# A change to a kernel

A Trainium2 kernel in Tile. Each change is traced through the code before it is run; then its result is given, and at the end why.

## The inputs

From the reference program:

~~~python
D_MODEL = 1024
BATCH = 1
SEQ = 2048
DEPTH = 1
MIX_WIDTH = D_MODEL
GLA_WIDTH = MIX_WIDTH // 2
GLA_HEADS = 4
GLA_DV = GLA_WIDTH // GLA_HEADS
GLA_DK = GLA_DV // 2
GLA_KEY_WIDTH = GLA_HEADS * GLA_DK
GATE_RANK = 16
GATE_TAU = 16.0
CHUNK = 64
FNET_WIDTH = MIX_WIDTH - GLA_WIDTH
FNET_GROUPS = 4
FNET_GDIM = FNET_WIDTH // FNET_GROUPS
LN_EPS = 1e-5
RMS_EPS = 1e-6
DEEPNORM_ALPHA = (2.0 * DEPTH) ** 0.25
DEEPNORM_BETA = (8.0 * DEPTH) ** -0.25
_SPLITS = [GLA_KEY_WIDTH,
           GLA_KEY_WIDTH,
           GLA_WIDTH,
           GATE_RANK,
           GATE_RANK,
           GLA_WIDTH,
           FNET_WIDTH,
           FNET_WIDTH]
IN_WIDTH = sum(_SPLITS)
_OFFSETS = list(np.cumsum(_SPLITS)[:-1])
kernel_name = "hybrid_gla_fnet_deepnorm_encoder"
_drawn_inputs = setup_inputs
def setup_inputs(seed: int = 0) -> dict:
    key = jax.random.key(seed)
    ks = jax.random.split(key, 12)
    x = jax.random.normal(ks[0], (BATCH, SEQ, D_MODEL), jnp.float32)
    w_in = jax.random.normal(ks[1], (DEPTH, D_MODEL, IN_WIDTH), jnp.float32) * D_MODEL ** -0.5
    v0, v1 = 2 * GLA_KEY_WIDTH, 2 * GLA_KEY_WIDTH + GLA_WIDTH
    w_in = w_in.at[:, :, v0:v1].multiply(DEEPNORM_BETA)
    w_gate_up_fwd = jax.random.normal(ks[2], (DEPTH, GATE_RANK, GLA_KEY_WIDTH), jnp.float32) * GATE_RANK ** -0.5
    b_gate_fwd = jax.random.normal(ks[3], (DEPTH, GLA_KEY_WIDTH), jnp.float32) * 0.1
    w_gate_up_bwd = jax.random.normal(ks[4], (DEPTH, GATE_RANK, GLA_KEY_WIDTH), jnp.float32) * GATE_RANK ** -0.5
    b_gate_bwd = jax.random.normal(ks[5], (DEPTH, GLA_KEY_WIDTH), jnp.float32) * 0.1
    gla_norm_g = 1.0 + 0.02 * jax.random.normal(ks[6], (DEPTH, GLA_WIDTH), jnp.float32)
    w_fnet = jax.random.normal(ks[7], (DEPTH, FNET_GROUPS, FNET_GDIM, FNET_GDIM), jnp.float32) * FNET_GDIM ** -0.5
    w_out = jax.random.normal(ks[8], (DEPTH, MIX_WIDTH, D_MODEL), jnp.float32) * (MIX_WIDTH ** -0.5 * DEEPNORM_BETA)
    ln_g = 1.0 + 0.02 * jax.random.normal(ks[9], (DEPTH, D_MODEL), jnp.float32)
    ln_b = 0.02 * jax.random.normal(ks[10], (DEPTH, D_MODEL), jnp.float32)
    return {"x": x, "w_in": w_in, "w_gate_up_fwd": w_gate_up_fwd, "b_gate_fwd": b_gate_fwd,
            "w_gate_up_bwd": w_gate_up_bwd, "b_gate_bwd": b_gate_bwd, "gla_norm_g": gla_norm_g,
            "w_fnet": w_fnet, "w_out": w_out, "ln_g": ln_g, "ln_b": ln_b}
def setup_inputs(seed=0):
    import zlib
    import numpy as np
    out = dict(_drawn_inputs(seed))
    spreads = {}
    factors = {'w_gate_up_fwd': 4.062,
     'b_gate_fwd': 8.0,
     'w_gate_up_bwd': 3.977,
     'b_gate_bwd': 8.0,
     'gla_norm_g': 8.0,
     'ln_g': 2.85,
     'ln_b': 2.921}
    for name, (base, spread) in spreads.items():
        noise = np.random.default_rng([zlib.crc32(name.encode()), seed]).standard_normal(out[name].shape)
        drawn = base * np.exp(spread * noise) if base else spread * noise
        out[name] = __import__('jax').numpy.asarray(drawn.astype(out[name].dtype))
    for name, factor in factors.items():
        out[name] = (out[name] * factor).astype(out[name].dtype)
    return out
~~~

## The kernel

This version passes the check below. Parts that the changes do not touch are left out, as marked.

~~~python
import math
from contextlib import ExitStack
import numpy as np
import concourse.bass as bass
import concourse.tile as tile
from concourse import mybir
F32 = mybir.dt.float32
F32R = mybir.dt.float32r
BF16 = mybir.dt.bfloat16
U8 = mybir.dt.uint8
I32 = mybir.dt.int32
AF = mybir.ActivationFunctionType
# ... lines 13 to 15 left out
P = 128
SEQ = 2048
DM = 1024
KB = DM // P
BLK = 256
NBLK = SEQ // BLK
NCH = SEQ // P
H = 4
TAU = 16.0
ALPHA = 2.0 ** 0.25
# ... lines 26 to 33 stand in the diff
    def __init__(self, tc, ctx, a):
        self.tc, self.nc, self.ctx, self.a = tc, tc.nc, ctx, a
    def pool(self, name, bufs=1, space=None, ctx=None):
        kw = {} if space is None else {"space": space}
        return (ctx or self.ctx).enter_context(self.tc.tile_pool(name=name, bufs=bufs, **kw))
    def split(self, hi, lo, src, lo_eng=None, hi_eng=None):
        nc = self.nc
        if hi_eng is None:
            nc.scalar.copy(out=hi, in_=src)
        else:
            hi_eng.tensor_copy(out=hi, in_=src)
        (lo_eng or nc.vector).tensor_tensor(out=lo, in0=src, in1=f32(hi), op=ALU.subtract)
    def load_w(self, tag, src, nkb, cols, eng=None):
        nc = self.nc
        w = self.wpool.tile([P, 2, nkb, cols], F32R, name=tag + "_w", tag=tag)
        for k in range(nkb):
            for c in range(0, cols, 512):
                cs = slice(c, c + 512)
                raw = self.xpool.tile([P, 512], F32, name="wraw", tag="wraw", bufs=4)
# ... lines 53 to 74 stand in the diff
        for hf in range(2):
            raw = self.xpool.tile([P, 4, BLK], F32, name="xraw", tag="xraw", bufs=2)
            nc.sync.dma_start(out=raw, in_=self.a["xt"][b, :, 4 * hf:4 * hf + 4, :])
            t = self.xpool.tile([P, 2, 4, BLK], F32R, name="xhl", tag="xhl", bufs=4)
            self.split(t[:, 0], t[:, 1], raw, lo_eng)
            halves.append(t)
        return halves
    def proj_t(self, ps, xh, w, c0):
        for k in range(KB):
            x = xh[k // 4]
            for i, (s, m) in enumerate(((0, 0), (0, 1), (1, 0))):
                self.nc.tensor.matmul(ps, w[:, s, k, c0:c0 + P], x[:, m, k % 4, :],
                                      start=(k == 0 and i == 0), stop=(k == KB - 1 and i == 2))
    def proj_n(self, ps, xh, w, t, c0, cols, ks=range(KB)):
        for k in ks:
            x = xh[k // 4]
            for i, (s, m) in enumerate(((0, 0), (0, 1), (1, 0))):
                self.nc.tensor.matmul(ps, x[:, s, k % 4, t * P:(t + 1) * P], w[:, m, k, c0:c0 + cols],
                                      start=(k == 0 and i == 0), stop=(k == KB - 1 and i == 2))
    def ps(self, tag, shape, bufs):
        return self.psum.tile(shape, F32, name=tag, tag=tag, bufs=bufs)
    def mm(self, shape):
        return self.ps("mm", shape, 4)
    def pa(self, shape):
        return self.ps("pa", shape, 2)
    def pg(self, shape):
        return self.ps("pg", shape, 2)
    def run(self):
        nc, a = self.nc, self.a
        self.const = self.pool("const")
# ... lines 105 to 111 stand in the diff
        self.q_d = [d.tile([P, 4, BLK], F32, name=f"q_d{b}") for b in range(NBLK)]
        self.oi_d = [d.tile([P, 2, 512], F32, name=f"oi_d{b}") for b in range(NBLK)]
        with ExitStack() as ctx:
            self.open_main(ctx)
            with ExitStack() as fctx:
                self.fpool = self.pool("pf", ctx=fctx)
                self.phase1()
                self.phase2()
            self.phase3()
            self.phase4()
        self.general()
    def open_main(self, ctx):
        self.mctx = ctx
        self.wpool = self.pool("wts", ctx=ctx)
# ... lines 126 to 214 stand in the diff
                nc.gpsimd.tensor_tensor(out=eo[:, 8:16], in0=u[:, 0:8], in1=u[:, 8:16], op=ALU.subtract)
                yield
                bb = u
                r = math.sqrt(0.5)
# ... lines 219 to 224 left out
                ADD, SUB = ALU.add, ALU.subtract
# ... lines 226 to 263 left out
                stt(BI(7), W2, c1, UA, SUB)
                stt(BI(3), W3, c1, UB)
# ... lines 266 to 272 stand in the diff
                        src = b4[:, :, 0:8:7, :]
# ... lines 274 to 279 stand in the diff
                m = len(ks)
                yp = self.pa([P, 2, 256])
                for i, k1 in enumerate(ks):
# ... lines 283 to 290 left out
                    seq = [(sl, off, s, mv) for sl, off in parts for s, mv in ((0, 0), (0, 1), (1, 0))]
# ... lines 292 to 296 left out
            def mixdown(g, ks, yhl, yv):
                gs = slice(g * P, (g + 1) * P)
                n = len(ks)
                if ks[0] == 0:
# ... lines 301 to 307 stand in the diff
                pq = []
# ... lines 309 to 315 stand in the diff
                nc.scalar.copy(out=qs[:, 0:n], in_=pq[0][:, 0:n])
                k0 = ks[0]
                nc.vector.tensor_tensor(out=yv[:, k0:k0 + n, :], in0=pq[1][:, 0:n], in1=qs[:, 0:n], op=ALU.add)
                nc.vector.tensor_tensor(out=yv[:, 16 - k0:16 - k0 - n:-1, ::-1], in0=pq[1][:, 0:n],
                                        in1=qs[:, 0:n], op=ALU.subtract)
            def gate_f(g, yf):
                for b in range(NBLK):
                    zf = fp.tile([P, BLK], F32, name="zfl", tag="zfl", bufs=3)
                    nc.sync.dma_start(out=zf, in_=self.zf_d[b][:, g, :])
                    yb = yf[:, b * BLK:(b + 1) * BLK]
                    nc.gpsimd.tensor_tensor(out=yb, in0=yb, in1=zf, op=ALU.mult)
                    if b % 2:
# ... lines 328 to 337 stand in the diff
                    nb = []
                    nf = fft(g + 1, nb) if g < 3 else iter(())
                    yf = fp.tile([P, SEQ], F32, name="yf", tag="yf", bufs=2)
                    yv = yf.rearrange("p (k r) -> p r k", r=16)
                    for ks in ((1, 2), (3, 4), (5, 6), (7,), (0, 8)):
                        yhl = stage2(g, bt, ks)
# ... lines 344 to 354 left out
                    bt = nb
                pend()
                yield
            def zg_all():
                for b in range(NBLK):
                    yield from zg_block(b)
            ga, gb = zg_all(), fnet_pe()
            def wvg_load():
# ... lines 363 to 373 stand in the diff
                    yield
                    if k >= 3:
                        raw, hi, lo = raws[k - 3]
                        with self.tc.issue_after(self.last_silu.ins):
# ... lines 378 to 380 left out
            la, lb, step = True, True, 0
            while la or lb:
                if step >= 18:
# ... lines 384 to 390 stand in the diff
            for _ in gw:
                pass
    def phase3(self):
        nc, a = self.nc, self.a
        V = nc.vector
        S = self.wpool.tile([P, NCH, 512], F32, name="S", tag="wC")
        self.S = S
# ... lines 398 to 402 left out
        alpha = self.const.tile([P, NCH, 4], F32, name="alpha")
        self.cend, self.cst, self.alpha = cend, cst, alpha
        ident, mf, mb, wg = self.ident, self.mf, self.mb, self.wg
        with self.tc.issue_after(self.last_silu.ins):
# ... lines 407 to 422 stand in the diff
                V.tensor_copy(out=rn[:, t, 64:96], in_=rn[:, t, 0:32])
                V.tensor_tensor(out=rn[:, t, 32:64].bitcast(F32R), in0=sl, in1=rn[:, t, 0:32], op=ALU.subtract)
            state = {}
            def pw_part(xh, t, blk):
# ... lines 427 to 436 left out
            def gates(b, blk):
# ... lines 438 to 441 left out
                for t in range(2):
                    nc.tensor.transpose(tp[0:96, t], rn[:, t], ident)
                nc.scalar.copy(out=R[0:96], in_=tp[0:96].rearrange("p t j -> p (t j)"))
# ... lines 445 to 451 stand in the diff
                    gi = g[:, 2 * i:2 * i + 2]
                    nc.scalar.activation(out=gi, in_=z, func=AF.Abs)
                    with self.tc.issue_after(self.preload.ins):
                        nc.scalar.activation(out=gi, in_=gi, func=AF.Exp, scale=-1.0)
# ... lines 456 to 461 left out
                V.tensor_tensor_scan(out=c2[0:64], data0=r2[0:64], data1=g2[0:64], initial=0.0,
                                     op0=ALU.mult, op1=ALU.add)
                V.tensor_tensor_scan(out=c2[64:128, ::-1], data0=r2[64:128, ::-1], data1=g2[64:128, ::-1], initial=0.0,
                                     op0=ALU.mult, op1=ALU.add)
# ... lines 466 to 471 stand in the diff
                V.tensor_copy(out=cmid[:, cs_], in_=cv[:, :, :, MID])
                V.tensor_copy(out=cend[0:64, cs_], in_=gv[0:64, :, :, P - 1])
# ... lines 474 to 477 left out
                nc.scalar.activation(out=eq, in_=g, func=AF.Exp, scale=1.0 / TAU)
                nc.scalar.activation(out=g, in_=g, func=AF.Exp, scale=-1.0 / TAU)
                blk["eq"], blk["ek"] = eq, g
            def scaled(o, e, ps):
# ... lines 482 to 494 stand in the diff
                ts_ = slice(t * P, (t + 1) * P)
                af = self.pa([P, 4, P])
# ... lines 497 to 503 stand in the diff
                    nc.tensor.transpose(kt[:, h], k[:, h, ts_], ident)
                at = gp.tile([P, 4, P], F32, name="at", tag="at", bufs=2)
                V.tensor_tensor(out=at, in0=af, in1=mf.rearrange("p (o i) -> p o i", o=1).broadcast_to([P, 4, P]), op=ALU.mult)
                V.copy_predicated(at.rearrange("p h i -> p (h i)"), mb, ab.rearrange("p h i -> p (h i)"))
                ks = gp.tile([P, 4, P], F32, name="ks", tag="ks", bufs=2)
                nc.scalar.copy(out=ks, in_=kt)
                blk["at"], blk["ks"] = at, ks
            def gla_b(b, t, blk):
                n = 2 * b + t
                at, ks, v = blk["at"], blk["ks"], blk["v"][t]
# ... lines 514 to 526 left out
            def alphas(b):
                n0, n1 = 2 * b, 2 * b + 1
                lo = max(n0 - 1, 0)
# ... lines 530 to 536 left out
            for b in range(NBLK):
                xh = self.load_x(b)
                rn = gp.tile([P, 2, 96], F32, name="rn", tag="rn", bufs=2)
                blk = {"v": [], "rn": rn}
                pw_part(xh, 0, blk)
                if prev:
# ... lines 543 to 548 stand in the diff
                alphas(b)
# ... lines 550 to 556 stand in the diff
                    self.chain_f(2 * b - 2, 2 * b)
                if b > 0:
# ... lines 559 to 566 stand in the diff
                if 0 < b < NBLK - 1:
                    pv_part(xh, 1, blk)
                prev = blk
            b = NBLK
            self.p4_start(prev)
# ... lines 572 to 578 stand in the diff
        V, nc = self.nc.vector, self.nc
        fl = gp.tile([P, NCH * 4], F32, name="fl")
        V.scalar_tensor_tensor(out=fl, in0=self.cend.rearrange("p n h -> p (n h)"), scalar=-1.0,
                               in1=self.cst.rearrange("p n h -> p (n h)"), op0=ALU.mult, op1=ALU.max)
        fm = gp.tile([P, 2], F32, name="fm")
        V.tensor_reduce(out=fm[:, 0:1], in_=fl, axis=mybir.AxisListType.X, op=ALU.max)
        V.tensor_scalar(out=fm[:, 1:2], in0=fm[:, 0:1], scalar1=LIMIT * TAU, scalar2=None, op0=ALU.is_gt)
        fs = self.pg([1, 1])
        one = gp.tile([P, 1], F32, name="fone")
# ... lines 588 to 590 left out
        V.tensor_copy(out=self.flag, in_=fs)
# ... lines 592 to 598 left out
        self.head = {n: self.p4_head(n) for n in (NCH - 1, NCH - 2)}
# ... lines 600 to 603 left out
        mf = d["mf"] = self.xpool.tile([P, 4, BLK], F32, name="mf4", tag="xraw", bufs=2)
# ... lines 605 to 610 left out
    def general(self):
        reg = self.nc.values_load(self.flag[0:1, 0:1], min_val=0, max_val=P)
        with self.tc.If(reg > 0):
            with ExitStack() as ctx:
                gp = self.pool("gen", ctx=ctx)
                for h in range(H):
                    self.general_head(gp, h)
            with ExitStack() as ctx:
                self.open_main(ctx)
# ... lines 620 to 625 stand in the diff
        nc, a = self.nc, self.a
        V = nc.vector
        wq = gp.tile([P, KB, 2, 64], F32, name="gwq", tag="gwq")
        wk = gp.tile([P, KB, 2, 64], F32, name="gwk", tag="gwk")
        wv = gp.tile([P, KB, P], F32, name="gwv", tag="gwv")
        wl = gp.tile([P, KB, 32], F32, name="gwl", tag="gwl")
        wz = gp.tile([33, P], F32, name="gwz", tag="gwz")
# ... lines 633 to 639 left out
        one = gp.tile([P, 1], F32, name="gone", tag="gone")
# ... lines 641 to 669 left out
            s = gp.tile([P, SEQ], F32, name="gs", tag="gs")
# ... lines 671 to 688 left out
    def chain_step(self, dst, src, n, dr):
        ds = slice(64 * dr, 64 * dr + 64)
        S = self.S
        E = self.nc.gpsimd
        E.tensor_tensor(out=S[ds, dst], in0=S[ds, dst], in1=S[ds, src], op=ALU.add)
        d3 = S[ds, dst].rearrange("p (h v) -> p h v", h=4)
        al = self.alpha[ds, n].rearrange("p (h o) -> p h o", o=1).broadcast_to([64, 4, P])
        E.tensor_tensor(out=d3, in0=d3, in1=al, op=ALU.mult)
    def chain_f(self, n0, n1):
        for n in range(max(n0 - 1, 0), min(n1 - 1, NCH - 1)):
            if n + 1 < NCH:
                self.chain_step(n + 1, n, n, 0)
    def p4_head(self, n):
        t = n % 2
# ... lines 703 to 718 stand in the diff
        V = nc.vector
        with ExitStack() as ctx:
            p4 = self.pool("p4", ctx=ctx)
            lng = p4.tile([P, DM], F32, name="lng")
# ... lines 723 to 731 left out
            def prep(n):
# ... lines 733 to 742 left out
                xr = p4.tile([P, DM], F32, name="xr", tag="xr", bufs=2)
# ... lines 744 to 761 left out
            def norm(c):
                ms = self.pg([P, 512])
                nc.tensor.matmul(ms, ones, c["shl"][:, 0], start=True, stop=False)
                nc.tensor.matmul(ms, ones, c["shl"][:, 1], start=False, stop=True)
                rs, o, zg, mix = c["sq"], c["o"], c["zg"], c["mix"]
                nc.scalar.activation(out=rs, in_=ms, func=AF.Ln, bias=e1[:, 0:1], scale=1.0)
                nc.scalar.activation(out=rs, in_=rs, func=AF.Exp, scale=-0.5)
                V.tensor_tensor(out=o, in0=o, in1=rs, op=ALU.mult)
                o3 = o.rearrange("p (h j) -> p h j", h=4)
                zgm[c["n"]] = nc.gpsimd.tensor_tensor(out=zg, in0=o3, in1=zg, op=ALU.mult)
                self.split(mix[:, 0, 0:4], mix[:, 1, 0:4], zg)
# ... lines 773 to 785 stand in the diff
                if n == 0:
                    for hf in range(2):
                        hs = slice(hf * 512, hf * 512 + 512)
                        V.scalar_tensor_tensor(out=r[:, hs], in0=r[:, hs], scalar=mv[:, 0:1], in1=lng[:, hs],
                                               op0=ALU.subtract, op1=ALU.mult)
                        V.scalar_tensor_tensor(out=r[:, hs], in0=r[:, hs], scalar=mv[:, 2:3], in1=lnb[:, hs],
                                               op0=ALU.mult, op1=ALU.add)
                        nc.sync.dma_start(out=a["out"][n * P:(n + 1) * P, hs], in_=r[:, hs])
                    return
                nc.scalar.activation(out=r, in_=r, func=AF.Identity, bias=mv[:, 3:4], scale=mv[:, 2:3])
# ... lines 796 to 814 stand in the diff
    f = lambda n: np.asarray(inp[n])
    x = f("x")[0]
# ... lines 817 to 827 left out
    wg = np.zeros((97, 4, 2, 64), np.float32)
# ... lines 829 to 859 left out
~~~

## The check

Each version is built for the chip and then run in the instruction-level simulator with its race detector on. The run must end, and the outputs must be finite and agree with the reference within bounds. A version can fail by a data race, a semaphore race, a deadlock, NaN or inf, wrong values, a read of memory that it has not written, or a refusal by the build. The simulator fills memory that was never written with NaN and refuses most reads of bytes that still belong to an earlier tile. Tile gives a tile its slot at its first write; tiles of one tag take their slots in the order in which the code first writes them, while other ready work may be reordered; a deadlock over slots is found when the kernel is built.

## Change 1, to the kernel above

~~~diff
--- before.py
+++ after.py
@@ -26,8 +26,11 @@
 LN_EPS = 1e-5
 RMS_EPS64 = 64e-6
 MID = 63
+WARM = 0
 LIMIT = 28.0
-CAP = math.exp(LIMIT + 1.0)
+NS = 6
+AT = (9, 5, 3, 1)
+CAP = (LIMIT + 1.0) * TAU
 def f32(ap):
     return ap.bitcast(F32)
 class Kern:
@@ -53,22 +56,6 @@
                 nc.sync.dma_start(out=raw, in_=src[:, k, cs])
                 self.split(w[:, 0, k, cs], w[:, 1, k, cs], raw, eng, eng)
         return w
-    def load_first(self):
-        nc, a = self.nc, self.a
-        w = self.wpool.tile([P, 2, KB, 512], F32R, name="wA_w", tag="wA")
-        halves = []
-        for hf in range(2):
-            xr = self.xpool.tile([P, 4, BLK], F32, name="xraw", tag="xraw", bufs=2)
-            t = self.xpool.tile([P, 2, 4, BLK], F32R, name="xhl", tag="xhl", bufs=4)
-            halves.append(t)
-            for k in range(4):
-                kb = 4 * hf + k
-                nc.sync.dma_start(out=xr[:, k], in_=a["xt"][0, :, kb, :])
-                wr = self.xpool.tile([P, 512], F32, name="wraw", tag="wraw", bufs=4)
-                nc.sync.dma_start(out=wr, in_=a["w_u"][:, kb, :])
-                self.split(t[:, 0, k], t[:, 1, k], xr[:, k])
-                self.split(w[:, 0, kb], w[:, 1, kb], wr)
-        return halves, w
     def load_x(self, b, lo_eng=None):
         nc = self.nc
         halves = []
@@ -105,7 +92,7 @@
         self.dram = self.pool("scr", space=DRAM)
         self.psum = self.pool("psum", space=PSUM)
         d = self.dram
-        self.u_d = [d.tile([P, 512], F32, name=f"u_d{n}") for n in range(NCH)]
+        self.u_d = [d.tile([P, 2, 512], F32, name=f"u_d{b}") for b in range(NBLK)]
         self.zf_d = [d.tile([P, 4, BLK], F32, name=f"zf_d{b}") for b in range(NBLK)]
         self.zg_d = [d.tile([P, 4, BLK], F32, name=f"zg_d{b}") for b in range(NBLK)]
         self.mf_d = d.tile([P, 4, SEQ], F32, name="mf_d")
@@ -126,89 +113,258 @@
         self.xpool = self.pool("xs", ctx=ctx)
     def phase1(self):
         nc, a = self.nc, self.a
+        V, G = nc.vector, nc.gpsimd
+        ADD, SUB = ALU.add, ALU.subtract
         with ExitStack() as ctx:
             st = self.pool("p1", ctx=ctx)
-            x0, wu = self.load_first()
+            wt = {}
+            raw_w = self.wpool.tile([P, 2, 4, 4, BLK], F32, name="raww", tag="wA")
+            big = [self.wpool.tile([P, 4, 2, 4, BLK], F32R, name=t + "_s", tag=t) for t in ("wC", "wB")]
+            for t, cs in zip(big, (((0, 1), (0, 2), (0, 6), (0, 5)), ((1, 6), (1, 5), (0, 3), (1, 3)))):
+                for j, c in enumerate(cs):
+                    wt[c] = [t[:, j, i] for i in range(2)]
+            for j, c in enumerate((1, 2)):
+                wt[1, c] = [self.fpool.tile([P, 4, BLK], F32R, name="w4", tag=f"h{2 * j + i}") for i in range(2)]
+            W = lambda u, c, i: wt[u, c][i]
+            RW = lambda u, q: raw_w[:, u, q]
+            src = (a["w_u"], a["w_zf"])
+            def w_load(u, q):
+                nc.sync.dma_start(out=RW(u, q), in_=src[u][:, q // 2 * 4:q // 2 * 4 + 4, q % 2 * BLK:(q % 2 + 1) * BLK])
+            def w_split(u, c, raw, eng=None):
+                self.split(W(u, c, 0), W(u, c, 1), raw, eng)
+            ts = {}
+            def w_sums(u):
+                E, eng = (G, G) if u else (V, None)
+                t = ts[u] = [[(st if u else self.fpool).tile([P, 2, BLK], F32, name="ws", tag=f"t{n}") for n in (2, 3)],
+                             [self.xpool.tile([P, 2, BLK], F32, name="ws", tag="wraw", bufs=4) for _ in range(2)]]
+                r = lambda q, h: RW(u, q)[:, 2 * h:2 * h + 2]
+                def sub(o, x, y):
+                    E.tensor_tensor(out=o, in0=x, in1=y, op=SUB)
+                for h in range(2):
+                    sub(t[h][0], r(1, h), r(0, h))
+                    sub(t[h][1], r(3, h), t[h][0])
+                yield
+                w_half(u, 6, 1, eng)
+                yield
+                w_half(u, 5, 0, eng)
+                for h in range(2):
+                    sub(t[h][0], r(3, h), r(1, h))
+                    sub(t[h][1], t[h][1], r(2, h))
+                w_split(u, 3, RW(u, 3), eng)
+                yield
+                yield
+                w_half(u, 7, 0, eng)
+                yield
+                w_half(u, 4, 1, eng)
+                yield
+            def w_half(u, c, o, eng):
+                for h in range(2):
+                    ks = slice(2 * h, 2 * h + 2)
+                    self.split(W(u, c, 0)[:, ks], W(u, c, 1)[:, ks], ts[u][h][o], eng)
+            cnt = [0, 0]
+            def slot(dt=F32R):
+                i = cnt[0] % NS
+                cnt[0] += 1
+                return (self.xpool if i < 4 else st).tile([P, 2, 4, BLK], dt, name="x", tag="xhl" if i < 4 else "xh2",
+                                                          bufs=4 if i < 4 else NS - 4)
+            def quad_x(p, q):
+                return a["xt"][2 * p + q // 2][:, q % 2 * 4:q % 2 * 4 + 4]
+            def x_raw(p, q, load=True):
+                i = cnt[1] % 4
+                cnt[1] += 1
+                t = (self.xpool if i < 2 else st).tile([P, 4, BLK], F32, name="xraw", tag="xraw", bufs=2)
+                if load:
+                    nc.sync.dma_start(out=t, in_=quad_x(p, q))
+                return t
+            def x_split(x, c, raw):
+                if c not in x:
+                    x[c] = slot()
+                self.split(x[c][:, 0], x[c][:, 1], raw)
+            def x_sum(o, i, j, op=SUB):
+                V.tensor_tensor(out=o, in0=i, in1=j, op=op)
+            def x_rest(x, a11, a12, a21, a22):
+                x_sum(a21, a21, a22, ADD)
+                x_sum(a11, a21, a11)
+                x_split(x, 6, a11)
+                x_split(x, 5, a21)
+                x_sum(a21, a22, a11)
+                x_sum(a12, a12, a11)
+                yield
+                x_split(x, 3, a12)
+                yield
+                x_split(x, 7, a21)
+                yield
+                x_split(x, 4, a22)
+                yield
+            def x_prep(p, x):
+                a11 = x_raw(p, 0)
+                x_split(x, 1, a11)
+                yield
+                a12 = x_raw(p, 1)
+                x_split(x, 2, a12)
+                yield
+                yield from x_rest(x, a11, a12, x_raw(p, 2), x_raw(p, 3))
+            def first(x, xn):
+                x[1] = slot()
+                a11 = x_raw(0, 0, False)
+                for k in range(4):
+                    nc.sync.dma_start(out=RW(0, 0)[:, k], in_=a["w_u"][:, k, 0:BLK])
+                    nc.sync.dma_start(out=a11[:, k], in_=a["xt"][0, :, k])
+                    self.split(W(0, 1, 0)[:, k], W(0, 1, 1)[:, k], RW(0, 0)[:, k])
+                    self.split(x[1][:, 0, k], x[1][:, 1, k], a11[:, k], None, V if k == 0 else None)
+                w_load(1, 0)
+                w_split(1, 1, RW(1, 0))
+                a12 = x_raw(0, 1)
+                for u in range(2):
+                    w_load(u, 2)
+                yield 0, 1
+                x_split(x, 2, a12)
+                for u in range(2):
+                    w_split(u, 2, RW(u, 2))
+                an = slot(F32)
+                nc.sync.dma_start(out=an[:, 0], in_=quad_x(1, 0))
+                a21 = x_raw(0, 2)
+                a22 = x_raw(0, 3)
+                for u in range(2):
+                    w_load(u, 1)
+                    w_load(u, 3)
+                    if u == 0:
+                        nc.sync.dma_start(out=an[:, 1], in_=quad_x(1, 1))
+                yield 0, 2
+                x_split(xn, 1, an[:, 0])
+                yield 1, 1
+                x_split(xn, 2, an[:, 1])
+                ws = [w_sums(u) for u in range(2)]
+                for w in ws:
+                    next(w)
+                yield 1, 2
+                xr = x_rest(x, a11, a12, a21, a22)
+                for i in ORDER:
+                    if i != 5:
+                        next(xr)
+                    if i == 7:
+                        t = self.wpool.tile([P, 4, 2, 4, BLK], F32R, name="wA_s", tag="wA")
+                        for j, c in enumerate(((0, 7), (1, 7), (0, 4), (1, 4))):
+                            wt[c] = [t[:, j, i] for i in range(2)]
+                    for w in ws:
+                        next(w)
+                    yield 0, i
+            def second(x):
+                yield from x_rest(x, *[x_raw(1, q) for q in range(4)])
+            ORDER = (6, 5, 3, 7, 4)
+            def product(u, c, x):
+                ps = self.mm([P, 2, BLK])
+                w, xc = wt[u, c], [x[c][:, i] for i in range(2)]
+                s_, m_ = (xc, w) if u == 0 else (w, xc)
+                for i in range(2):
+                    for k in range(4):
+                        for j, (s, m) in enumerate(((0, 0), (0, 1), (1, 0))):
+                            nc.tensor.matmul(ps[:, i], s_[s][:, k, i * P:(i + 1) * P], m_[m][:, k],
+                                             start=(k == 0 and j == 0), stop=(k == 3 and j == 2))
+                return ps
+            acc = {}
+            def tmp(p, u, n):
+                if p == 1 and n == 0:
+                    acc[p, u, n] = self.xpool.tile([P, 2, BLK], F32, name=f"t{u}{n}", tag="wraw", bufs=4)
+                else:
+                    acc[p, u, n] = (st if u else self.fpool).tile([P, 2, BLK], F32, name=f"t{u}{n}", tag=f"t{n}")
+            def store(u, n, p, i, j):
+                t = acc.pop((p, u, n))
+                if u:
+                    nc.scalar.activation(out=t, in_=t, func=AF.Silu)
+                    nc.sync.dma_start(out=self.zf_d[2 * p + i][:, 2 * j:2 * j + 2], in_=t)
+                else:
+                    nc.sync.dma_start(out=self.u_d[2 * p + i][:, :, j * BLK:(j + 1) * BLK], in_=t)
+            def run(u, c, p, x):
+                ps = product(u, c, x)
+                T = lambda n: acc[p, u, n]
+                if c == 1:
+                    tmp(p, u, 0)
+                    nc.scalar.copy(out=T(0), in_=ps)
+                elif c == 2:
+                    tmp(p, u, 1)
+                    V.tensor_tensor(out=T(1), in0=ps, in1=T(0), op=ADD)
+                    store(u, 1, p, 0, 0)
+                elif c in (6, 7):
+                    V.tensor_tensor(out=T(0), in0=ps, in1=T(0), op=ADD)
+                    if c == 7:
+                        G.tensor_tensor(out=T(2), in0=T(2), in1=T(0), op=ADD)
+                        store(u, 2, p, 1, 1)
+                elif c == 5:
+                    tmp(p, u, 2)
+                    tmp(p, u, 3)
+                    nc.scalar.copy(out=T(2), in_=ps)
+                    G.tensor_tensor(out=T(3), in0=T(2), in1=T(0), op=ADD)
+                elif c == 3:
+                    V.tensor_tensor(out=T(3), in0=ps, in1=T(3), op=ADD)
+                    store(u, 3, p, 0, 1)
+                else:
+                    V.tensor_tensor(out=T(0), in0=T(0), in1=ps, op=SUB)
+                    store(u, 0, p, 1, 0)
+            NP = NBLK // 2
+            xs = [{} for _ in range(NP)]
+            both = lambda p, cs: [(u, c, p) for c in cs for u in range(2)]
+            for p, c in first(xs[0], xs[1]):
+                for u in range(2):
+                    run(u, c, p, xs[p])
             self.gn = self.const.tile([P, 4], F32, name="gn")
             nc.sync.dma_start(out=self.gn, in_=a["gn"])
-            wz = self.load_w("wB", a["w_zf"], KB, 512)
-            for b in range(NBLK):
-                xh = x0 if b == 0 else self.load_x(b)
-                pu = [self.mm([P, 512]) for _ in range(2)]
-                if b == 0:
-                    for k in range(KB):
-                        for t in range(2):
-                            self.proj_n(pu[t], xh, wu, t, 0, 512, (k,))
-                for t in range(2):
-                    ps = pu[t]
-                    if b > 0:
-                        self.proj_n(ps, xh, wu, t, 0, 512)
-                    us = st.tile([P, 512], F32, name="us", tag="us", bufs=3)
-                    nc.vector.tensor_copy(out=us, in_=ps)
-                    nc.sync.dma_start(out=self.u_d[2 * b + t], in_=us)
-                zs = st.tile([P, 4, BLK], F32, name="zs", tag="zs", bufs=2)
-                for c in range(4):
-                    ps = self.mm([P, BLK])
-                    self.proj_t(ps, xh, wz, c * P)
-                    nc.scalar.activation(out=zs[:, c], in_=ps, func=AF.Silu)
-                nc.sync.dma_start(out=self.zf_d[b], in_=zs)
-                if b == 3:
-                    self.wzg = self.load_w("wC", a["w_zg"], KB, 512)
-                if b == 5:
-                    ident = self.ident = self.const.tile([P, P], F32, name="ident")
-                    nc.sync.dma_start(out=ident, in_=a["ident"])
-                    mf = self.mf = self.const.tile([P, P], F32, name="mf")
-                    nc.sync.dma_start(out=mf, in_=a["maskf"])
-                    mb = self.mb = self.const.tile([P, 512], U8, name="mb")
-                    nc.vector.tensor_scalar(out=mb.rearrange("p (h i) -> p h i", h=4),
-                                            in0=mf.rearrange("p (o i) -> p o i", o=1).broadcast_to([P, 4, P]),
-                                            scalar1=0.0, scalar2=None, op0=ALU.is_equal)
-                    wgr = self.xpool.tile([97, 512], F32, name="wgr", tag="wraw", bufs=4)
-                    wg = self.wg = self.const.tile([98, 512], F32R, name="wg")
-                    wgl = self.xpool.tile([97, 512], F32R, name="wgl", tag="wraw", bufs=4)
-                    nc.sync.dma_start(out=wgr, in_=a["wg"])
-                    nc.scalar.copy(out=wg[0:97], in_=wgr)
-                    nc.vector.tensor_tensor(out=wgl, in0=wgr, in1=f32(wg[0:97]), op=ALU.subtract)
-                    nc.vector.tensor_copy(out=wg[64:96], in_=f32(wgl[64:96]))
-                    wlo_d = self.dram.tile([1, 512], F32, name="wlo_d")
-                    nc.sync.dma_start(out=wlo_d, in_=f32(wgl[96:97]))
-                    nc.sync.dma_start(out=f32(wg[97:98]), in_=wlo_d)
-                if b == 4:
-                    cs = self.xpool.tile([P, 2, P], F32, name="cs", tag="wraw", bufs=4)
-                    nc.sync.dma_start(out=cs, in_=a["cs"])
-                    wf = self.xpool.tile([P, 512], F32, name="wf", tag="wraw", bufs=4)
-                    nc.sync.dma_start(out=wf, in_=a["wf"])
-                    wcs = self.wcs = self.fpool.tile([P, 2, 2, 512], F32R, name="wcs")
-                    for i in range(2):
-                        ps = self.pa([P, 512])
-                        nc.tensor.matmul(ps, cs[:, i], wf, start=True, stop=True)
-                        self.split(wcs[:, i, 0], wcs[:, i, 1], ps)
+            nxt = second(xs[1])
+            for p in range(1, NP):
+                for _ in nxt:
+                    pass
+                nxt = x_prep(p + 1, xs[p + 1]) if p + 1 < NP else iter(())
+                order = ((1, 2) if p > 1 else ()) + ORDER
+                seq = both(p, order)
+                if p == NP - 1:
+                    seq = seq[:4] + [(0, 6, p), (0, 5, p), (1, 6, p), (1, 5, p)] + seq[8:]
+                for n, (u, c, _) in enumerate(seq):
+                    run(u, c, p, xs[p])
+                    if len(seq) - n in AT:
+                        next(nxt, None)
+                    if p == NP - 1 and (u, c) == (1, 6):
+                        self.wzg = self.load_w("wC", a["w_zg"], KB, 512)
+                if p == 1:
+                    self.consts()
+    def consts(self):
+        nc, a = self.nc, self.a
+        ident = self.ident = self.const.tile([P, P], F32, name="ident")
+        nc.sync.dma_start(out=ident, in_=a["ident"])
+        mf = self.mf = self.const.tile([P, P], F32, name="mf")
+        nc.sync.dma_start(out=mf, in_=a["maskf"])
+        mb = self.mb = self.const.tile([P, 512], U8, name="mb")
+        nc.vector.tensor_scalar(out=mb.rearrange("p (h i) -> p h i", h=4),
+                                in0=mf.rearrange("p (o i) -> p o i", o=1).broadcast_to([P, 4, P]),
+                                scalar1=0.0, scalar2=None, op0=ALU.is_equal)
+        wgr = self.xpool.tile([97, 512], F32, name="wgr", tag="wraw", bufs=4)
+        wg = self.wg = self.const.tile([98, 512], F32R, name="wg")
+        wgl = self.xpool.tile([97, 512], F32R, name="wgl", tag="wraw", bufs=4)
+        nc.sync.dma_start(out=wgr, in_=a["wg"])
+        nc.scalar.copy(out=wg[0:97], in_=wgr)
+        nc.vector.tensor_tensor(out=wgl, in0=wgr, in1=f32(wg[0:97]), op=ALU.subtract)
+        nc.vector.tensor_copy(out=wg[64:96], in_=f32(wgl[64:96]))
+        wlo_d = self.dram.tile([1, 512], F32, name="wlo_d")
+        nc.sync.dma_start(out=wlo_d, in_=f32(wgl[96:97]))
+        nc.sync.dma_start(out=f32(wg[97:98]), in_=wlo_d)
     def phase2(self):
         nc, a = self.nc, self.a
         with ExitStack() as ctx:
             fp = self.pool("p2", ctx=ctx)
-            et = self.wpool.tile([P, 2, 9, 384], F32R, name="et", tag="wB")
-            for k in range(9):
-                raw = self.xpool.tile([P, 384], F32, name="eraw", tag="wraw", bufs=4)
-                nc.sync.dma_start(out=raw, in_=a["etab"][:, k])
-                self.split(et[:, 0, k], et[:, 1, k], raw)
-            wcs = self.wcs
-            def zg_block(b):
-                xh = self.load_x(b, nc.gpsimd)
-                for c in range(4):
-                    zs = fp.tile([P, BLK], F32, name="zs2", tag="zs2", bufs=4)
-                    ps = self.mm([P, BLK])
-                    self.proj_t(ps, xh, self.wzg, c * P)
-                    self.last_silu = nc.scalar.activation(out=zs, in_=ps, func=AF.Silu)
-                    nc.scalar.activation(out=zs, in_=zs, func=AF.Copy, scale=self.gn[:, c:c + 1])
-                    nc.sync.dma_start(out=self.zg_d[b][:, c], in_=zs)
-                    yield
+            cw = self.xpool.tile([P, 768], F32, name="cw", tag="xraw", bufs=2)
+            cs, wf = cw[:, 0:256].rearrange("p (i c) -> p i c", i=2), cw[:, 256:768]
+            nc.sync.dma_start(out=cs, in_=a["cs"])
+            nc.sync.dma_start(out=wf, in_=a["wf"])
+            wcs = [[self.fpool.tile([P, 512], F32R, name="wcs", tag=f"t{2 * i + j}") for j in range(2)] for i in range(2)]
+            for i in range(2):
+                ps = self.pa([P, 512])
+                nc.tensor.matmul(ps, cs[:, i], wf, start=True, stop=True)
+                self.split(wcs[i][0], wcs[i][1], ps)
             fw = self.wpool.tile([P, 56, P], F32, name="fw", tag="wA")
             def fft(g, out):
                 V = nc.vector
                 u = fw[:, 16 * (g % 2):16 * (g % 2) + 16]
-                for n in range(NCH):
-                    nc.sync.dma_start(out=u[:, n], in_=self.u_d[n][:, g * P:(g + 1) * P])
+                for b in range(NBLK):
+                    nc.sync.dma_start(out=u[:, 2 * b:2 * b + 2], in_=self.u_d[b][:, :, g * P:(g + 1) * P])
                 eo = fw[:, 32:48]
                 tm = fw[:, 48:56]
                 V.tensor_tensor(out=eo[:, 0:8], in0=u[:, 0:8], in1=u[:, 8:16], op=ALU.add)
@@ -266,7 +422,7 @@
                 stt(BI(5), W3, c1, UB, SUB)
                 b4 = bb.rearrange("p (i k) c -> p i k c", k=8)
                 for i, (lo, st) in enumerate(((1, 1), (3, 1), (5, 1), (0, 7))):
-                    t = fp.tile([P, 2, 4, P], F32R, name="bhl", tag="bhl", bufs=4)
+                    t = self.fpool.tile([P, 2, 4, P], F32R, name="bhl", tag=f"h{i}")
                     if i < 3:
                         src = b4[:, :, lo:lo + 2, :]
                     else:
@@ -274,6 +430,24 @@
                     self.split(t[:, 0].rearrange("p (i k) c -> p i k c", k=2),
                                t[:, 1].rearrange("p (i k) c -> p i k c", k=2), src)
                     out.append(t)
+                    yield
+            bt0 = []
+            for _ in fft(0, bt0):
+                pass
+            et = self.wpool.tile([P, 2, 9, 384], F32R, name="et", tag="wB")
+            for k in range(9):
+                raw = self.xpool.tile([P, 384], F32, name="eraw", tag="wraw", bufs=4)
+                nc.sync.dma_start(out=raw, in_=a["etab"][:, k])
+                self.split(et[:, 0, k], et[:, 1, k], raw)
+            def zg_block(b):
+                xh = self.load_x(b, nc.gpsimd)
+                for c in range(4):
+                    zs = fp.tile([P, BLK], F32, name="zs2", tag="zs2", bufs=4)
+                    ps = self.mm([P, BLK])
+                    self.proj_t(ps, xh, self.wzg, c * P)
+                    self.last_silu = nc.scalar.activation(out=zs, in_=ps, func=AF.Silu)
+                    nc.scalar.activation(out=zs, in_=zs, func=AF.Copy, scale=self.gn[:, c:c + 1])
+                    nc.sync.dma_start(out=self.zg_d[b][:, c], in_=zs)
                     yield
             def stage2(g, bt, ks):
                 yhl = fp.tile([P, 2, 2, 256], F32R, name="yhl", tag="yhl", bufs=2)
@@ -301,7 +475,7 @@
                     pp = self.pg([P, 2, P])
                     seq = [(i, s, mv) for i in range(2) for s, mv in ((0, 0), (0, 1), (1, 0))]
                     for j, (i, s, mv) in enumerate(seq):
-                        nc.tensor.matmul(pp, wcs[:, i, s, gs], yhl[:, mv, 0:2, i * P:(i + 1) * P],
+                        nc.tensor.matmul(pp, wcs[i][s][:, gs], yhl[:, mv, 0:2, i * P:(i + 1) * P],
                                          start=(j == 0), stop=(j == 5))
                     nc.scalar.copy(out=yv[:, 0:9:8, :], in_=pp)
                     return
@@ -309,7 +483,7 @@
                 for i in (1, 0):
                     pp = self.pg([P, 2, P])
                     for j, (s, mv) in enumerate(((0, 0), (0, 1), (1, 0))):
-                        nc.tensor.matmul(pp[:, 0:n], wcs[:, i, s, gs], yhl[:, mv, 0:n, i * P:(i + 1) * P],
+                        nc.tensor.matmul(pp[:, 0:n], wcs[i][s][:, gs], yhl[:, mv, 0:n, i * P:(i + 1) * P],
                                          start=(j == 0), stop=(j == 2))
                     pq.append(pp)
                 qs = fp.tile([P, 2, P], F32, name="qs", tag="qs")
@@ -328,10 +502,8 @@
                         bs = slice((b - 1) * BLK, (b + 1) * BLK)
                         nc.sync.dma_start(out=self.mf_d[:, g, bs], in_=yf[:, bs])
             def fnet_pe():
-                bt = []
-                for _ in fft(0, bt):
-                    pass
-                for _ in range(5):
+                bt = bt0
+                for _ in range(WARM):
                     yield
                 pend = None
                 for g in range(4):
@@ -363,11 +535,11 @@
                 w = self.wvg = self.wpool.tile([P, 2, KB, 544], F32R, name="wA_w", tag="wA")
                 raws = []
                 for k in range(KB + 4):
-                    if k < KB:
+                    if 0 < k <= KB:
                         raw = self.xpool.tile([P, 512], F32, name="wraw", tag="wraw", bufs=4)
-                        nc.sync.dma_start(out=raw, in_=a["w_vg"][:, k, 0:512])
-                        raws.append((raw, w[:, 0, k, 0:512], w[:, 1, k, 0:512]))
-                    elif k == KB:
+                        nc.sync.dma_start(out=raw, in_=a["w_vg"][:, k - 1, 0:512])
+                        raws.append((raw, w[:, 0, k - 1, 0:512], w[:, 1, k - 1, 0:512]))
+                    elif k == 0:
                         raw = self.xpool.tile([P, KB, 32], F32, name="wraw", tag="wraw", bufs=4)
                         nc.sync.dma_start(out=raw, in_=a["w_vg"][:, :, 512:544])
                         raws.append((raw, w[:, 0, :, 512:544], w[:, 1, :, 512:544]))
@@ -384,7 +556,7 @@
                     next(gw, 0)
                 if la:
                     la = next(ga, 0) is None
-                for _ in range(2 if step > 5 else 1):
+                for _ in range(2 if step > WARM else 1):
                     if lb:
                         lb = next(gb, 0) is None
                 step += 1
@@ -407,16 +579,15 @@
             self.preload = nc.scalar.preload_act_table_set("natural_log_exp_and_others")
         self.px = self.pool("px", ctx=self.mctx)
         wvg = self.wvg
-        wqk = self.load_w("wB", a["w_qk"], KB, 512)
         with ExitStack() as ctx:
             gp = self.pool("p3", ctx=ctx)
             rst = gp.tile([P, 2, 512], BF16, name="rst")
-            nc.vector.memset(rst, 1.0)
+            nc.gpsimd.memset(rst, 1.0)
             rv = rst.rearrange("p t (s j) -> p (t s) j", j=P)
-            nc.vector.memset(rv[0:64, :, 0:1], 0.0)
-            nc.vector.memset(rv[64:128, :, P - 1:P], 0.0)
+            nc.gpsimd.memset(rv[0:64, :, 0:1], 0.0)
+            nc.gpsimd.memset(rv[64:128, :, P - 1:P], 0.0)
             one = gp.tile([P, 1], F32, name="one")
-            nc.vector.memset(one, 1.0)
+            nc.gpsimd.memset(one, 1.0)
             def gate_evac(pg_, t, rn):
                 sl = pg_[:, 240:272]
                 nc.scalar.copy(out=rn[:, t, 0:32].bitcast(F32R), in_=sl)
@@ -445,7 +616,7 @@
                 g = gp.tile([P, 4, BLK], F32, name="g", tag="g", bufs=2)
                 zs = []
                 for i in range(2):
-                    z = self.pg([P, 2, BLK])
+                    z = self.mm([P, 2, BLK])
                     for h in range(2):
                         hh = 2 * i + h
                         nc.tensor.matmul(z[:, h], wg[:, hh * P:(hh + 1) * P], R, start=True, stop=True)
@@ -466,6 +637,7 @@
                 c8 = c.rearrange("p h (t j) -> p (h t) j", j=P)
                 g8 = g.rearrange("p h (t j) -> p (h t) j", j=P)
                 V.tensor_tensor(out=g8, in0=c8, in1=c8[:, :, MID:MID + 1].broadcast_to([P, 8, P]), op=ALU.subtract)
+                V.tensor_scalar(out=g8, in0=g8, scalar1=-CAP, scalar2=CAP, op0=ALU.max, op1=ALU.min)
                 cv = c.rearrange("p h (t j) -> p t h j", j=P)
                 gv = g.rearrange("p h (t j) -> p t h j", j=P)
                 cs_ = slice(2 * b, 2 * b + 2)
@@ -482,13 +654,12 @@
                 for par in range(2):
                     for dr in range(2):
                         ds = slice(64 * dr, 64 * dr + 64)
-                        V.scalar_tensor_tensor(out=o[ds, par::2], in0=e[ds, par::2], scalar=CAP,
-                                               in1=ps[64 * par:64 * par + 64], op0=ALU.min, op1=ALU.mult)
+                        V.tensor_tensor(out=o[ds, par::2], in0=e[ds, par::2], in1=ps[64 * par:64 * par + 64], op=ALU.mult)
                 return o
-            def qk(xh, c0):
+            def qk(xh, c0, w):
                 ps = self.mm([P, 2, BLK])
                 for i in range(2):
-                    self.proj_t(ps[:, i], xh, wqk, c0 + i * P)
+                    self.proj_t(ps[:, i], xh, w, c0 + i * P)
                 return ps
             def gla_a(b, t, blk):
                 q, k = blk["q"], blk["k"]
@@ -497,7 +668,6 @@
                 ab = self.pa([P, 4, P])
                 for h in range(4):
                     nc.tensor.matmul(af[:, h], k[0:64, h, ts_], q[0:64, h, ts_], start=True, stop=True)
-                for h in range(4):
                     nc.tensor.matmul(ab[:, h], k[64:128, h, ts_], q[64:128, h, ts_], start=True, stop=True)
                 kt = self.pg([P, 4, P])
                 for h in range(4):
@@ -543,6 +713,8 @@
                     gla_a(b - 1, 0, prev)
                 pw_part(xh, 1, blk)
                 if b == 0:
+                    wqk = self.load_w("wB", a["w_qk"], KB, 512)
+                if b == 0:
                     pv_part(xh, 0, blk)
                     pv_part(xh, 1, blk)
                 gates(b, blk)
@@ -550,7 +722,10 @@
                 if prev:
                     gla_b(b - 1, 0, prev)
                     gla_a(b - 1, 1, prev)
-                qps = qk(xh, 0)
+                if b == NBLK - 1:
+                    kps = qk(xh, 256, wqk)
+                    blk["k"] = scaled(gp.tile([P, 4, BLK], F32, name="kp", tag="kp"), blk["ek"], kps)
+                qps = qk(xh, 0, wqk)
                 blk["q"] = scaled(self.px.tile([P, 4, BLK], F32, name="qp", tag="qp", bufs=2), blk["eq"], qps)
                 if prev:
                     gla_b(b - 1, 1, prev)
@@ -559,8 +734,9 @@
                     pv_part(xh, 0, blk)
                 if b == NBLK - 1:
                     pv_part(xh, 1, blk)
-                kps = qk(xh, 256)
-                blk["k"] = scaled(gp.tile([P, 4, BLK], F32, name="kp", tag="kp"), blk["ek"], kps)
+                if b < NBLK - 1:
+                    kps = qk(xh, 256, wqk)
+                    blk["k"] = scaled(gp.tile([P, 4, BLK], F32, name="kp", tag="kp"), blk["ek"], kps)
                 blk["oi"] = self.px.tile([P, 2, 512], F32, name="oi", tag="oi", bufs=2)
                 if b < NBLK - 1:
                     nc.sync.dma_start(out=self.q_d[b], in_=blk["q"])
@@ -572,7 +748,6 @@
             for t in range(2):
                 gla_a(b - 1, t, prev)
                 gla_b(b - 1, t, prev)
-                self.outp(self.head[NCH - 1 - t], [4, 5, 6, 7])
             self.chain_f(2 * b - 2, 2 * b)
             self.find_range(gp)
     def find_range(self, gp):
@@ -620,6 +795,8 @@
                 self.px = self.pool("px0", ctx=ctx)
                 self.S = self.wpool.tile([P, NCH, 512], F32, name="S0", tag="wC")
                 self.nc.vector.memset(self.S, 0.0)
+                for b in range(NBLK):
+                    self.nc.sync.dma_start(out=self.q_d[b], in_=self.S[:, 0:2].rearrange("p n (h t) -> p (n h) t", h=2))
                 self.p4_start()
                 self.phase4()
     def general_head(self, gp, h):
@@ -703,16 +880,15 @@
         mix = self.xpool.tile([P, 2, 8, P], F32R, name="mix", tag="xhl", bufs=4)
         self.split(mix[:, 0, 4:8], mix[:, 1, 4:8], self.blks[n // 2]["mf"][:, :, t * P:(t + 1) * P])
         return {"mix": mix}
-    def outp(self, c, ebs, halves=(0, 1)):
+    def outp(self, c, ebs, halves=(0, 1), cuts=((0, 512), (512, 512))):
         nc = self.nc
         w = self.wof if ebs[0] >= 4 else self.wog
         if ebs[0] >= 4:
-            c["y"] = [self.mm([P, 512]) for _ in range(2)]
-        for hf in halves:
-            y = c["y"][hf]
+            c.setdefault("y", []).extend((self.mm([P, cuts[i][1]]), *cuts[i]) for i in halves)
+        for y, lo, m in c["y"][halves[0]:halves[-1] + 1]:
             for eb in ebs:
-                for i, (s, m) in enumerate(((0, 0), (0, 1), (1, 0))):
-                    nc.tensor.matmul(y, c["mix"][:, s, eb], w[:, m, eb % 4, hf * 512:hf * 512 + 512],
+                for i, (s, v) in enumerate(((0, 0), (0, 1), (1, 0))):
+                    nc.tensor.matmul(y, c["mix"][:, s, eb], w[:, v, eb % 4, lo:lo + m],
                                      start=(eb == 4 and i == 0), stop=(eb == 3 and i == 2))
     def phase4(self):
         nc, a = self.nc, self.a
@@ -773,13 +949,15 @@
             def finish(n, c):
                 xr = c["xr"]
                 r = p4.tile([P, DM], F32, name="r", tag="r", bufs=2)
-                st = p4.tile([P, 2, 6], F32, name="st", tag="st", bufs=2)
-                for hf, y in enumerate(c["y"]):
-                    hs = slice(hf * 512, hf * 512 + 512)
+                st = p4.tile([P, 4, 6], F32, name="st", tag="st", bufs=2)
+                w = min(m for _, _, m in c["y"])
+                for y, lo, m in c["y"]:
+                    hs = slice(lo, lo + m)
                     V.scalar_tensor_tensor(out=r[:, hs], in0=xr[:, hs], scalar=ALPHA, in1=y, op0=ALU.mult, op1=ALU.add)
-                    V.bn_stats(out=st[:, hf], in_=r[:, hs])
+                    for i in range(lo // w, (lo + m) // w):
+                        V.bn_stats(out=st[:, i], in_=r[:, i * w:i * w + w])
                 mv = p4.tile([P, 4], F32, name="mv", tag="mv", bufs=2)
-                V.bn_aggr(out=mv[:, 0:2], in_=st)
+                V.bn_aggr(out=mv[:, 0:2], in_=st[:, 0:DM // w])
                 nc.scalar.activation(out=mv[:, 2:3], in_=mv[:, 1:2], func=AF.Ln, bias=e1[:, 1:2], scale=1.0)
                 nc.scalar.activation(out=mv[:, 2:3], in_=mv[:, 2:3], func=AF.Exp, scale=-0.5)
                 V.scalar_tensor_tensor(out=mv[:, 3:4], in0=mv[:, 0:1], scalar=-1.0, in1=mv[:, 2:3], op0=ALU.mult, op1=ALU.mult)
@@ -796,19 +974,22 @@
                 V.tensor_tensor(out=r, in0=r, in1=lng, op=ALU.mult)
                 nc.gpsimd.tensor_tensor(out=r, in0=r, in1=lnb, op=ALU.add)
                 nc.sync.dma_start(out=a["out"][n * P:(n + 1) * P, :], in_=r)
-            cur = prep(NCH - 1)
-            first = True
+            self.outp(self.head[NCH - 1], [4, 5, 6, 7])
+            cur, h = prep(NCH - 1), self.head[NCH - 2]
+            self.outp(h, [4, 5, 6, 7], (0,))
+            norm(cur)
+            self.outp(h, [4, 5, 6, 7], (1,))
             for n in range(NCH - 1, -1, -1):
                 nxt = prep(n - 1) if n > 0 else None
                 if "y" not in cur:
-                    self.outp(cur, [4, 5, 6, 7])
-                if first:
-                    norm(cur)
-                    first = False
+                    if n > 0:
+                        self.outp(cur, [4, 5, 6, 7])
+                    else:
+                        self.outp(cur, [4, 5, 6, 7], (0, 1, 2), ((0, 512), (512, 256), (768, 256)))
                 self.outp(cur, [0, 1, 2, 3], (0,))
                 if nxt:
                     norm(nxt)
-                self.outp(cur, [0, 1, 2, 3], (1,))
+                self.outp(cur, [0, 1, 2, 3], range(1, len(cur["y"])))
                 finish(n, cur)
                 cur = nxt
 def _layout(inp):
~~~

### Trace

1. Hunks in order.
- Constants: `WARM`, `NS = 6`, `AT`; `CAP` becomes (28+1)*16 = 464.
- `load_first` removed.
- `u_d`: 8 DRAM tiles `[P, 2, 512]` in place of 16.
- `phase1`: rewritten with seven products per 2x2 block. Tags are wA, wB, wC, h0..h3, t0..t3, xhl, xh2, xraw, wraw (bufs 4), PSUM mm.
- `consts`: the former `b == 5` block.
- `phase2`: `wcs` in t0..t3, `bhl` in h0..h3, `et` after `fft(0)`.
- `wvg_load`: the 32-column part comes first.
- `phase3`: memsets on gpsimd, `z` in mm, clamp on `g8`, `wqk` loaded later, q/k order for the last block.
- `general`: `q_d` zeroed. `outp`, `finish`, `phase4`: cuts of y for n = 0.

2. Does the product algebra hold? `x_rest` gives a21 = A21+A22 = S1 and a11 = S1-A11 = S2. It then gives a21 = A22-S2 = A11-A21 = S3 and a12 = A12-S2 = S4. `w_sums` gives T1 = B12-B11, T2 = B22-T1, T3 = B22-B12, T4 = T2-B21. In `run`, C11 = P1+P2, C12 = P1+P6+P5+P3, C22 = P1+P6+P7+P5 and C21 = P1+P6+P7-P4. These are Winograd's identities, so the values are right if the code runs.

3. Are product shape and PSUM use legal? `ps[:, i]` is 256 fp32, and both halves fill one 2 KiB bank. Group i = 0 finishes before group i = 1 starts. By the Trainium skill's PSUM page a first matmul clears the bank's bits and keeps the data, so the first half survives. The stores write `u_d[2p+i][:, :, j*256:...]` and `zf_d[2p+i][:, 2j:2j+2]`, both `[P, 2, 256]`. Closed.

4. Slots t2/t3 in `fpool`. `w_sums(0)` first writes its h = 0 tiles there. `run(0,5,0)` then wants `T(2)` in t2 while `w_half(u, 7, 0, eng)` comes later in the code. Is that a cycle? `w_half(0,7)` does not read `T(2)`, so it may be scheduled ahead if its other operands and its destination can be had. Its destination is `W(0,7)`, from `t = self.wpool.tile([P, 4, 2, 4, BLK], F32R, name="wA_s", tag="wA")`. That tile shares tag wA with `raw_w`, and `wpool` has one buffer per tag by default. So `w_half(0,7)` waits until every accessor of `raw_w` has run.

5. Accessors of `raw_w`. It is one tile `[P, 2, 4, 4, BLK]` for both u. They are the DMAs, the splits of quadrants 0, 2 and 3, and all `sub` calls of `w_sums(0)` and `w_sums(1)` that read `r(q, h)`. Among them, for u = 1 and h = 1, is `sub(t[h][0], r(1, h), r(0, h))`, whose output is a wraw tile.

6. Count of wraw, `bufs=4`, in order of first write during `first`.
- `yield 0, 1` and `yield 0, 2`: `tmp(0,u,0)` and `tmp(0,u,1)` use t0 and t1. No wraw.
- `yield 1, 1`: `run(0,1,1,xs[1])` calls `tmp(1,0,0)`. The branch `if p == 1 and n == 0:` takes `self.xpool.tile(... tag="wraw", bufs=4)`, and `nc.scalar.copy(out=T(0), in_=ps)` writes it: slot 1. `run(1,1,1,...)` does the same: slot 2.
- After resumption, `ws = [w_sums(u) for u in range(2)]` and `next(w)`. For u = 0, `[self.xpool.tile([P, 2, BLK], ... tag="wraw", bufs=4) for _ in range(2)]` has its two h = 1 tiles written: slots 3 and 4.
- For u = 1, two more wraw tiles are first written. These are the fifth and sixth.

7. Can one of the four slots be freed before the fifth is written?
- Slots 1 and 2, `acc[1,u,0]`: the last use is `V.tensor_tensor(out=T(0), in0=T(0), in1=ps, op=SUB)` at c = 4 of p = 1, then its store. That product reads `wt[u, 4]`, which lies in `wA_s` through `enumerate(((0, 7), (1, 7), (0, 4), (1, 4)))`.
- Slot 3, `ts[0][1][0]`: its last readers are in `w_half(0, 7, 0, ...)`, which write `W(0,7)` in `wA_s`.
- Slot 4, `ts[0][1][1]`: its last readers are in `w_half(0, 4, 1, ...)`, which write `W(0,4)` in `wA_s`.
Each of the four needs `wA_s` to have its slot first.

8. Can `wA_s` be had first? It needs `raw_w` released. That needs the `w_sums(1)` subtraction for h = 1, and this needs a fifth wraw slot. The circle is: ts[1][1][0] waits for a wraw slot, the wraw slots wait for writes to or reads from `wA_s`, `wA_s` waits for `raw_w`, and `raw_w` waits for the subtraction that writes ts[1][1][0].

9. Does reordering open it? Tiles of one tag are first written in code order, and both `T(0)` tiles of p = 1 precede the ws tiles, because `yield 1, 1` stands before `ws = ...`. Doing other ready work early removes no link in step 8. The generator sequence confirms that `w_half(0,7)` targets `wA_s`. The first `next` computes T1 and T2, i = 6 does half 6, i = 5 does half 5, T3, T4 and split 3, i = 3 passes the empty yield, and i = 7 creates `wA_s` before `next(w)` does half 7. The cycle is firm.

10. Other slots of the start. `xs[0]` 1, 2, the raw `an`, then `xs[1]` 1, 2 and `xs[0]` 6 make six, four in xhl and two in xh2. `xs[0]` 1 is freed by the p = 0, c = 1 products, so the rotation can proceed. The `a11` and `a21` updates in xraw are in place. Nothing else binds here.

11. `phase2`: `wcs` in t0..t3 waits for phase 1's u = 0 stores, which do not need it. `bhl` in h0..h3 gives four slots in the same rotation as four buffers of one tag. `cw` is 3 KiB in a 4 KiB xraw slot. Whole-kernel SBUF space cannot be summed, since several pools are partly left out.

12. `phase3` clamp: `g8` is bounded to ±464, so the exponentials stay near e^29. The range test is `is_gt` against 28*16 = 448, below 464, so clamped chunk ends still raise the flag. gpsimd memsets write SBUF only, which is legal. `z` of 2 KiB fits an mm bank.

13. `general`: `S[:, 0:2]` viewed as `p (n h) t` is `[P, 4, 256]`, equal to `q_d[b]`. `outp` at n = 0 uses three mm tiles, below the four. `finish` has w = 256, four `bn_stats` and `st[:, 0:4]`; otherwise w = 512 and two. Both cover 1024 columns.

14. Weighing: the algebra, shapes, PSUM use and later phases close. The wraw demand in `first` is six live tiles against four slots, tied through tag wA into a cycle that no schedule avoids. It is met when slots are given out, before any value is computed. The forecast is a deadlock found at build.

Verdict before the run: it deadlocks (chance of passing: 4 in 100).

### Result

The version deadlocked.

~~~text
DeadlockException: Deadlock detected!
Tile ws_355 (needed by I-359, InstTensorTensor from kernel.py::142) is waiting for a slot of tag 'wraw' of pool 'xs' (bufs=4); all of that tag's slots are held by t00_313, t10_340, ws_347, ws_348.
Tile wA_s_627 (needed by I-632, InstTensorCopy from kernel.py::45) is waiting for a slot of tag 'wA' of pool 'wts' (bufs=1); all of that tag's slots are held by raww_116.
Tile t02_533 (needed by I-535, InstTensorCopy from kernel.py::296) is waiting for a slot of tag 't2' of pool 'pf' (bufs=1); all of that tag's slots are held by ws_345.
Tile mm_596 (needed by I-597, InstMatmult from kernel.py::262) is waiting for a slot of tag 'mm' (without tag= or offset=, a tile's tag is its name) of pool 'psum' (bufs=4); all of that tag's slots are held by mm_462, mm_508, mm_537, mm_569.
Tile xraw_840 (needed by I-841, InstDMACopy from kernel.py::177) is waiting for a slot of tag 'xraw' (without tag= or offset=, a tile's tag is its name) of pool 'xs' (bufs=2); all of that tag's slots are held by xraw_761, xraw_763.
Tile xraw_1020 (needed by I-1021, InstDMACopy from kernel.py::177) is waiting for a slot of tag 'xraw' (without tag= or offset=, a tile's tag is its name) of pool 'p1' (bufs=2); all of that tag's slots are held by xraw_765, xraw_767.
Tile x_774 (needed by I-775, InstTensorCopy from kernel.py::45) is waiting for a slot of tag 'xh2' of pool 'p1' (bufs=2); all of that tag's slots are held by x_420, x_771.
Tile x_779 (needed by I-780, InstTensorCopy from kernel.py::45) is waiting for a slot of tag 'xhl' of pool 'xs' (bufs=4); all of that tag's slots are held by x_423, x_566, x_624, x_693.
If the tiles on a line above must be live at the same time, raise bufs= for their tag or give some of them another tag.
  line 1036, in kernel: with tile.TileContext(nc) as tc:
~~~

## Trying a fix

Steps 6 to 8 found it: `ws_355` is the fifth `wraw` tile, behind `t00_313`, `t10_340`, `ws_347`, `ws_348`, while `wA_s_627` waits for `raww_116`. A repair must supply two buffers outside `wraw`; the spent `an` has room and needs no added SBUF.

~~~diff
--- before.py
+++ after.py
@@ -134,8 +134,9 @@
                 self.split(W(u, c, 0), W(u, c, 1), raw, eng)
             ts = {}
-            def w_sums(u):
+            def w_sums(u, an):
                 E, eng = (G, G) if u else (V, None)
                 t = ts[u] = [[(st if u else self.fpool).tile([P, 2, BLK], F32, name="ws", tag=f"t{n}") for n in (2, 3)],
-                             [self.xpool.tile([P, 2, BLK], F32, name="ws", tag="wraw", bufs=4) for _ in range(2)]]
+                             [an[:, 0, 2 * o:2 * o + 2] if u else
+                              self.xpool.tile([P, 2, BLK], F32, name="ws", tag="wraw", bufs=4) for o in range(2)]]
                 r = lambda q, h: RW(u, q)[:, 2 * h:2 * h + 2]
                 def sub(o, x, y):
@@ -235,5 +236,5 @@
                 yield 1, 1
                 x_split(xn, 2, an[:, 1])
-                ws = [w_sums(u) for u in range(2)]
+                ws = [w_sums(u, an) for u in range(2)]
                 for w in ws:
                     next(w)
~~~

Exactly four `wraw` tiles remain live, so all reads of `raw_w` can finish and `wA_s` gets its slot. Both splits of `an` precede its overwriting. It now stays live until half 4 for u = 1, so an `xhl` tile such as that of product 7 may wait; the halves do not depend on that tile. SBUF size is unchanged. A hidden fault in a later phase is the main remaining risk. Chance of passing: 80 in 100.

The patched version passed the check.

The run confirms that four `wraw` slots suffice once both h = 1 sums of u = 1 lie in `an`, and that the later phases pass; the patched version was not run on a chip. It cures the fault and keeps the change's products. It gives up the early release of `an`: a later `xhl` tile may wait for half 4 of u = 1 if no other slot of that tag is free. Product 7's operand, named before the run, need not wait for that half, since it can take the slot of `xs[1]` 1, which its own products free. Two buffers outside `wraw` were also not the only possible repair: the build's message names a higher `bufs=` for the tag, and whether that would fit in SBUF is not shown. The `T(0)` tiles in `tmp` were another place to mend.

## Why change 1 failed

The deciding rule comes from the check: a tile gets its slot at its first write, and that write waits until a slot of its tag is free. Buffers whose last uses all depend on the waiting write are never freed.

In the kernel before the change, the phase 1 `wraw` tiles were short-lived. Their last uses were splits, a matmul, or for `wgl` a copy and a DMA, and none waited for a reused weight slot.

On a chip. The build stops while the instructions are being ordered, so no program exists and nothing reaches a chip.

The trace in hindsight. Steps 6 to 8 decided it, and they hold. The build's message settles the question in step 9, whether reordering could open the circle: it could not. The sums in step 2 and the later phases in steps 11 to 13 were not settled by that build, which stopped earlier. The patched version keeps those lines and passed. Step 11 left the total SBUF space open because of left-out lines; the patch adds no tile, and the build accepted the layout.

To carry over. When a change puts long-lived accumulators into a tag that also serves temporaries, count the tiles live together at each resume of the generators. For each holder, check whether its last use needs a tile that waits, through another tag, for the blocked write.
